# A change to a kernel

A Trainium2 kernel in Tile. Each change is traced through the code before it is run; then its result is given, and at the end why.

## The inputs

From the reference program:

~~~python
D_MODEL = 1024
BATCH = 1
SEQ = 128
DEPTH = 4
DEC_BATCH = 1
DEC_SEQ = 1024
PAST_LEN = 256
GRID_W = 64
N_MIXERS = 3
N_HYENA = (DEPTH + 2) // 3
N_MLA = (DEPTH + 1) // 3
N_RWKV = DEPTH // 3
DEEPNORM_ALPHA = (2.0 * DEPTH) ** 0.25
DEEPNORM_BETA = (8.0 * DEPTH) ** -0.25
LN_EPS = 1e-5
RMS_EPS = 1e-6
HY_WIDTH = D_MODEL
HY_BANDS = 16
HY_EMB = 1 + 2 * HY_BANDS
HY_FFN = 64
HY_DECAY_MIN = -math.log(1e-2) / 1.5
HY_DECAY_MAX = -math.log(1e-2) / 0.3
MLA_HEADS = 16
MLA_Q_RANK = 256
MLA_KV_RANK = 128
MLA_NOPE_DIM = 64
MLA_ROPE_DIM = 32
MLA_V_DIM = 64
ROPE_BASE = 10000.0
Q_BLOCK = 128
RW_HEAD_DIM = 64
RW_HEADS = D_MODEL // RW_HEAD_DIM
RW_DECAY_LORA = 64
RW_A_LORA = 64
RW_GN_EPS = 64e-5
kernel_name = 'hybrid_hyena_mla_rwkv7_diffusion_step'
~~~

The reference program's inputs, by name, type and shape:

~~~text
x_prompt: float32 [1, 128, 1024]
x_sample: float32 [1, 1024, 1024]
cache_mla_ckv: float32 [1, 1, 256, 128]
cache_mla_kpe: float32 [1, 1, 256, 32]
state_rwkv: float32 [1, 1, 2, 16, 64, 64]
c: float32 [1, 1024]
c_ctx: float32 [1024]
mod_w: float32 [4, 1024, 3072]
mod_b: float32 [4, 3072]
ln_g: float32 [4, 1024]
ln_b: float32 [4, 1024]
hy_w_in: float32 [2, 1024, 4096]
hy_conv_w: float32 [2, 3, 3072]
hy_conv_b: float32 [2, 3072]
hy_ffn_w1: float32 [2, 33, 64]
hy_ffn_b1: float32 [2, 64]
hy_ffn_w2: float32 [2, 64, 64]
hy_ffn_b2: float32 [2, 64]
hy_ffn_w3: float32 [2, 64, 2048]
hy_ffn_b3: float32 [2, 2048]
hy_freq: float32 [2, 2, 64]
hy_decay: float32 [2, 2, 1024]
hy_skip: float32 [2, 1024]
hy_w_out: float32 [2, 1024, 1024]
mla_w_in: float32 [1, 1024, 1440]
mla_q_norm: float32 [1, 256]
mla_kv_norm: float32 [1, 128]
mla_w_q_up: float32 [1, 256, 1536]
mla_w_kv_up: float32 [1, 128, 2048]
mla_w_out: float32 [1, 1024, 1024]
rw_mu: float32 [1, 6, 1024]
rw_w_in: float32 [1, 4, 1024, 1024]
rw_w0: float32 [1, 2, 1024]
rw_w1: float32 [1, 2, 1024, 64]
rw_w2: float32 [1, 2, 64, 1024]
rw_a0: float32 [1, 2, 1024]
rw_a1: float32 [1, 2, 1024, 64]
rw_a2: float32 [1, 2, 64, 1024]
rw_k_k: float32 [1, 1024]
rw_k_a: float32 [1, 1024]
rw_r_k: float32 [1, 16, 64]
rw_gn_g: float32 [1, 1024]
rw_gn_b: float32 [1, 1024]
rw_w_out: float32 [1, 1024, 1024]
~~~

## The kernel

This version passes the check below. Parts that the changes do not touch are left out, as marked.

~~~python
import math
from contextlib import ExitStack
import numpy as np
import concourse.bass as bass
import concourse.tile as tile
from concourse import mybir
from concourse.masks import make_identity
F32 = mybir.dt.float32
F32R = mybir.dt.float32r
F16 = mybir.dt.float16
AF = mybir.ActivationFunctionType
ALU = mybir.AluOpType
AX = mybir.AxisListType
# ... lines 14 to 16 left out
P = 128
# ... lines 18 to 21 left out
T = LS + LP
GRP = 384
NG = T // GRP
NT = T // P
# ... lines 26 to 39 left out
def dft_constants():
# ... lines 41 to 47 left out
    c0 = np.cos(w * 16 * np.outer(b, h))
# ... lines 49 to 90 left out
def hyena_positions():
    feats, ts = [], []
# ... lines 93 to 130 left out
        same = row // (2 * m) == colm // (2 * m)
# ... lines 132 to 145 left out
def weave(*jobs):
    for _ in woven(*jobs):
        pass
def woven(*jobs):
    jobs = [[j, 1.0, 0] if not isinstance(j, tuple) else [j[0], float(j[1]), 0] for j in jobs]
# ... lines 151 to 160 left out
    gens, live = list(gens), []
# ... lines 162 to 173 left out
def part_gen(gen, steps):
    for _ in range(steps):
        try:
            next(gen)
        except StopIteration:
            return
        yield
# ... lines 181 to 183 left out
NHP = 13
NM = 36
# ... lines 186 to 188 left out
class Prog:
    def __init__(self, ctx, tc, A, O):
# ... lines 191 to 195 left out
        self.wp = pool("wp", 2)
        self.mp = pool("mp", 2)
        self.dp = pool("dp", 1, space=DRAM)
        self.ps = pool("ps", 1, space=PSUM)
        self.set_banks()
        nc = self.nc
        self.ident = self.cp.tile([P, P], F32, name="ident")
        make_identity(nc, self.ident)
        self.ones = self.cp.tile([P, P], F32, name="ones")
# ... lines 205 to 213 left out
        for ts, b in kinds.items():
            turn = [b, 0]
            self.banks.update((t, turn) for t in ts.split("_"))
    def psum(self, tag):
        kind = self.banks[tag]
        b = kind[0][kind[1] % len(kind[0])]
        kind[1] += 1
        return self.ps.tile([P, 512], F32, tag=f"b{b}", name=f"ps_{tag}", bufs=1)
    def mm3(self, ps, lh, ll, rh, rl, start, stop):
        mm = self.nc.tensor.matmul
        mm(ps, lh, rh, start=start, stop=False)
        mm(ps, lh, rl, start=False, stop=False)
        mm(ps, ll, rh, start=False, stop=stop)
# ... lines 227 to 285 left out
    def mod_fast(self, i):
# ... lines 287 to 298 left out
        for part in range(4):
# ... lines 300 to 309 left out
            rows[part] = self.mp.tile([2, 512], F32, tag="mprod", name="mrow", bufs=1)
# ... lines 311 to 331 left out
    def next_group(self, i):
        if i % 3 == 2:
            self.h32.append(self.hp.tile([P, KC, GRP], F32, tag="big", name="h32"))
# ... lines 335 to 407 left out
    def dense_jobs(self, jobs, free=False):
# ... lines 409 to 425 left out
    def boundary(self, i, w_out, y_src, last):
# ... lines 427 to 429 left out
        with tc.tile_pool(name="bd", bufs=1, reuse_waits="tile") as pool:
# ... lines 431 to 512 left out
    def wout_half(self, w_out, half, turns=True):
# ... lines 514 to 518 left out
        for q in range(4):
            cols, src = slice(q * P, (q + 1) * P), slice(half * 512 + q * P, half * 512 + (q + 1) * P)
# ... lines 521 to 534 left out
    def load_cst(self, r, k, pool, bufs, raw=False):
# ... lines 536 to 551 left out
    def stage1_odd(self, xo, out, pool, w):
# ... lines 553 to 555 left out
        M, Ad, Su = ALU.mult, ALU.add, ALU.subtract
# ... lines 557 to 585 left out
    def stage1_even(self, xe, out, pool, w):
# ... lines 587 to 589 left out
        M, Ad, Su = ALU.mult, ALU.add, ALU.subtract
        A, B = [], []
        for a in range(4):
            x = new()
            tt(x, xe(a), xe(a + 4), Ad)
            A.append(x)
# ... lines 596 to 603 left out
        for a in range(4):
            x = new()
            tt(x, xe(a), xe(a + 4), Su)
            B.append(x)
# ... lines 608 to 616 left out
    def stage1_inv(self, u, out, pool, w):
# ... lines 618 to 620 left out
        M, Ad, Su = ALU.mult, ALU.add, ALU.subtract
        R = lambda r: u(r, 0)
        I = lambda r: u(r, 1)
# ... lines 624 to 679 left out
        mr, nr = new(), new()
        tt(mr, R(1), R(7), Su)
        tt(nr, R(3), R(5), Su)
        p1, p3 = new(), new()
        stt(p1, nr, TT, mr, op0=M, op1=Ad)
        stt(p3, mr, TT, nr, op0=M, op1=Su)
# ... lines 686 to 700 left out
    def sine(self, ps, w, freq, fb, y, k):
        nc = self.nc
        nc.scalar.activation(y, ps, AF.Identity, scale=freq, bias=fb)
        magic = 12582912.0
        nc.vector.tensor_scalar(k, y, 1.0 / (2 * math.pi), magic, op0=ALU.mult, op1=ALU.add)
# ... lines 706 to 708 left out
        nc.vector.scalar_tensor_tensor(y, k, -hi, y, op0=ALU.mult, op1=ALU.add)
        nc.vector.scalar_tensor_tensor(y, k, -lo, y, op0=ALU.mult, op1=ALU.add)
        nc.vector.tensor_scalar(y, y, 3.1415925, -3.1415925, op0=ALU.min, op1=ALU.max)
        nc.scalar.activation(w, y, AF.Sin)
    def features(self, j, pool, fd):
# ... lines 714 to 717 left out
        for k in range(2):
            nc.vector.tensor_tensor(fb[:, k:k + 1], small[:, k:k + 1], small[:, 2 + k:3 + k], ALU.mult)
# ... lines 720 to 724 left out
        def part(c):
            c0 = c * 512
            n = min(512, NPOS - c0)
            feat = pool.tile([HY_EMB, 512], F32, tag="fe", name="feat", bufs=3)[:, :n]
            nc.sync.dma_start(feat, A["feat"][:, c0:c0 + n])
            yield
            h = feat
            for k, w in enumerate((w1, w2)):
# ... lines 733 to 742 left out
            for k, x in enumerate((hi, lo)):
# ... lines 744 to 750 left out
        yield from pipelined(part(c) for c in (0, 2, 1, 3, 4))
    def filters(self, j, pool):
# ... lines 753 to 764 left out
        def weights(q):
# ... lines 766 to 769 left out
            cs = slice(q * UNIT, (q + 1) * UNIT)
            for d in range(2):
                wc = slice(d * D + q * UNIT, d * D + (q + 1) * UNIT)
# ... lines 773 to 780 left out
        def taps(q, s):
# ... lines 782 to 785 left out
            def tap(a):
# ... lines 787 to 791 left out
                for d in range(2):
                    self.mm3(ps[:, d], fe[:, d, 0], fe[:, d, 1], h[:, d], l[:, d], True, True)
                    t = (8 * d + a) if a < 8 else 16 + d
                    nc.scalar.activation(win[:, d], dec[:, d], AF.Exp, scale=tneg[:, t:t + 1])
                yield
                tm = self.mp.tile([P, 2, UNIT], F32, tag="modw", name="tm", bufs=2) if a < 8 else pr
                v.tensor_tensor(tm, ps, win, ALU.mult)
# ... lines 799 to 813 left out
        def spectrum(q, r, src):
# ... lines 815 to 824 left out
            for part in range(2):
                for k in range(2):
                    mh, ml = m[2 * part + k]
                    self.mm3(ps[:, part], mh, ml, sh[:, k], sl[:, k], k == 0, k == 1)
# ... lines 829 to 841 left out
        for q in range(NU):
            if q + 1 < NU:
                st.append(dict(w=weights(q + 1)))
            res, spec = residues(q, st[q]), spectra(q, st[q])
            yield from part_gen(res, 4)
            yield from woven((res, 4), (part_gen(spec, 4), 4))
            yield from woven((spec, 9), *([(taps(q + 1, st[q + 1]), 11)] if q + 1 < NU else []))
    def hyena(self, i, j, lead, rest):
# ... lines 850 to 860 left out
        def conv3(col, dst, then):
            s = {}
            def evac(g, ps):
# ... lines 864 to 870 left out
                for lo, hi in ((g * GRP, min((g + 1) * GRP, LS)), (LS, T)) if g == NG - 1 else (
# ... lines 872 to 875 left out
                    nc.scalar.activation(d[:, lo + z:hi + z], src, AF.Identity,
                                         scale=cw[:, 1, col:col + 1], bias=cw[:, 3, col:col + 1])
            def done():
                up, d = s["up"], s["dst"]
                for k, off in ((0, 0), (2, 2)):
                    v.scalar_tensor_tensor(d, up[:, off:off + W], cw[:, k, col:col + 1], d, op0=ALU.mult, op1=ALU.add)
# ... lines 882 to 886 left out
        def jobs_vx(q):
# ... lines 888 to 891 left out
            def times(b):
                return lambda x1: v.tensor_tensor(vxs[q][:, b], vxs[q][:, b], x1, ALU.mult)
            r = []
            for b in range(2):
                r.append(conv3(16 + 2 * q + b, lambda b=b: dst(b), lambda d: None))
                r.append(conv3(8 + 2 * q + b, row, times(b)))
            return r
        def jobs_gate(b):
            s = {}
            late = b >= GATES[0]
            def times(lo, hi):
                x0, z = s["x0"], s["z"]
                for lo, hi, o in ((lo, min(hi, LS), 0), (max(lo, LS), hi, 1)):
                    if lo < hi:
                        v.tensor_tensor(z[:, lo:hi], z[:, lo:hi], x0[:, lo + o:hi + o], ALU.mult)
            def evac(g, ps):
                if g == 0:
                    s["z"] = row()
                gs = slice(g * GRP, (g + 1) * GRP)
# ... lines 911 to 923 left out
        def blocks(q, pool):
# ... lines 925 to 927 left out
            for a in (8, 0, 2, 4, 6):
                ps = self.psum("tp")
                n = 1 if a == 8 else 2
                for c in range(n):
                    o = LS + 1 if a == 8 else (a + c) * P
                    for b in range(2):
                        nc.tensor.transpose(ps[:, (2 * c + b) * P:(2 * c + b + 1) * P], vx[:, b, o:o + P], self.ident)
# ... lines 935 to 937 left out
        def conv_long(q, keep, pool, xt, xp):
# ... lines 939 to 943 left out
            def residue(r):
# ... lines 945 to 956 left out
                for part in range(2):
                    for k in range(nk):
                        mh, ml = m[nk * part + k]
                        self.mm3(vp[:, part * UNIT:(part + 1) * UNIT], mh, ml, sh[:, k], sl[:, k],
# ... lines 961 to 965 left out
                for k in range(2):
                    v.tensor_tensor(m[:, k].rearrange("p c n -> p (c n)"), vp, kt[:, k * UNIT:(k + 2) * UNIT], ALU.mult)
# ... lines 968 to 979 left out
                elif r < 8:
# ... lines 981 to 1006 left out
        jobs, steps = [], []
        b = 0
        for q, n in enumerate(GATES):
# ... lines 1010 to 1014 left out
            steps.append(3 * len(new))
        dense = self.dense_jobs(jobs)
        with tc.tile_pool(name="hf", bufs=1, reuse_waits="tile") as fpool:
            self.set_banks(mm=(0, 1, 2), tp_ax_ft_sp=(3, 4, 5, 6, 7))
            flt = self.filters(j, fpool)
            if i == self.first:
                weave((part_gen(lead, 22), 22), (part_gen(flt, FLA), FLA))
                def begin():
                    for n in (4, 4, 3):
                        yield from part_gen(lead, n)
                        yield from part_gen(dense, 1)
                weave((begin(), 14), (part_gen(flt, FLT), FLT))
                steps[0] -= NG
            weave((flt, FLX - (FLT + FLA if i == self.first else 0)), (part_gen(dense, steps[0]), steps[0]))
# ... lines 1029 to 1032 left out
        for q in range(NU):
            xt, xp = blocks(q, keep)
            weave((conv_long(q, keep, wpool, xt, xp), LQ[q]), (part_gen(dense, steps[q + 1]), steps[q + 1]),
                  (part_gen(rest, 12 if q < NU - 1 else 99), 12))
        pools.close()
        self.set_banks()
        def load_y(t, ks, yh, yl):
            ts = slice(t * P, (t + 1) * P)
            y, g = (self.wp.tile([P, KC, P], F32, tag=tag, name=tag)[:, ks] for tag in ("wh", "wl"))
            for dst, src in ((y, ycd), (g, gd)):
                nc.sync.dma_start(dst, src[ks, :, ts].rearrange("k p n -> p k n"))
            v.tensor_tensor(y, y, g, ALU.mult)
            self.split(yh, yl, y, v)
        return load_y
    def mla(self, i, rest):
# ... lines 1048 to 1067 left out
        tp = tmp.enter_context(tc.tile_pool(name="ml0", bufs=1, reuse_waits="tile"))
# ... lines 1069 to 1076 left out
        weave(part_gen(dense, MZ))
        wh = tp.tile([P, KC, 416], F32R, name="wqh")
        wl = tp.tile([P, KC, 416], F32R, name="wql")
        for c0 in range(0, 416, P):
            n = min(P, 416 - c0)
            self.load_split(wh[:, :, c0:c0 + n], wl[:, :, c0:c0 + n], w_in[:, c0:c0 + n])
        kraw = tp.tile([P, NT, 32], F32, name="kraw")
        kvrow = tp.tile([P, P], F32, name="kvrow")
        nc.sync.dma_start(kvrow, A["mla_kv_norm"].partition_broadcast(P))
        def latents():
            for t in range(NT):
# ... lines 1088 to 1096 left out
                for c, n in ((0, 256), (1, P)):
                    nc.vector.tensor_scalar(ss[:, c:c + 1], ss[:, c:c + 1], 1.0 / n, RMS_EPS, op0=ALU.mult, op1=ALU.add)
# ... lines 1099 to 1101 left out
                nc.vector.tensor_scalar(qn[:, :256], ps[:, :256], ss[:, 0:1], None, op0=ALU.mult)
                nc.vector.tensor_scalar(qn[:, 256:], ps[:, 256:384], ss[:, 1:2], None, op0=ALU.mult)
                nc.vector.tensor_copy(kraw[:, t], ps[:, 384:416])
                if t == NT - 1:
                    co = tp.tile([P, P], F32, name="ckv_out")
                    nc.vector.tensor_tensor(co, qn[:, 256:], kvrow, ALU.mult)
                    nc.sync.dma_start(O["new_ckv"], co)
                    nc.sync.dma_start(O["new_kpe"], kraw[:, t])
                pt = self.psum("tp")
                for c in range(3):
                    nc.tensor.transpose(pt[:, c * P:(c + 1) * P], qn[:, c * P:(c + 1) * P], self.ident)
                for c in range(3):
                    src = pt[:, c * P:(c + 1) * P]
                    hi, lo = ((x[:, c, t * P:(t + 1) * P] for x in qT) if c < 2 else
                              (x[:, 256 + t * P:256 + (t + 1) * P] for x in cT))
                    nc.scalar.activation(hi, src, AF.Copy, scale=gq[:, c:c + 1])
                    nc.vector.scalar_tensor_tensor(lo, src, gq[:, c:c + 1], hi, op0=ALU.mult, op1=ALU.subtract)
                yield
        weave(latents())
        for t in range(2):
# ... lines 1122 to 1124 left out
            pt = self.psum("tp")[:, :P]
            nc.tensor.transpose(pt, cc, self.ident)
            hi, lo = (x[:, t * P:(t + 1) * P] for x in cT)
            nc.scalar.copy(hi, pt)
            nc.vector.tensor_tensor(lo, pt, hi, ALU.subtract)
        rk = tp.tile([P, 2, NT - 1, 32], F32, name="rk")
        nc.sync.dma_start(rk, A["rope_k"])
        rt = tp.tile([P, NT - 1, 32], F32, name="rt")
        ks = kraw[:, :NT - 1]
        nc.vector.tensor_tensor(kr[:, 2:10, 64:], ks, rk[:, 0], ALU.mult)
        for d0, s0 in ((0, 8), (8, 0), (16, 24), (24, 16)):
            nc.vector.tensor_tensor(rt[:, :, d0:d0 + 8], ks[:, :, s0:s0 + 8], rk[:, 1, :, d0:d0 + 8], ALU.mult)
        nc.vector.tensor_tensor(kr[:, 2:10, 64:], kr[:, 2:10, 64:], rt, ALU.add)
        nc.vector.tensor_copy(kr[:, 10, 64:], kraw[:, NT - 1])
        tmp.close()
        pool = pools.enter_context(tc.tile_pool(name="ml", bufs=1, reuse_waits="tile"))
        q32 = pool.tile([96, T], F32, name="q32")
        KH = [pool.tile([P, 2, NK * P], F32R, name=f"kh{b}") for b in range(3)]
        scale = 96.0 ** -0.5
        pairs, qhs = {}, {}
        def early():
            for c0 in range(0, NK, 4):
                n = min(4, NK - c0)
                pt = self.psum("tp")
                for c in range(n):
                    nc.tensor.transpose(pt[:96, c * P:(c + 1) * P], kr[:, c0 + c], self.ident)
                for kh in KH:
                    hi, lo = (kh[64:96, e, c0 * P:(c0 + n) * P] for e in range(2))
                    nc.scalar.copy(hi, pt[64:96, :n * P])
                    nc.vector.tensor_tensor(lo, pt[64:96, :n * P], hi, ALU.subtract)
                yield
            for kh in KH:
                nc.scalar.activation(kh[96:97, 0], kr.rearrange("p a b -> p (a b)")[96:97, 0:1].broadcast_to([1, NK * P]),
                                     AF.Identity, scale=0.0, bias=1.0)
# ... lines 1159 to 1162 left out
        def pair_weights(p):
            wkr = pool.tile([P, 2, P], F32, tag="wraw", name="wkr")
# ... lines 1165 to 1167 left out
            pairs[p] = [wk]
        def pair_values(p):
            wk, vp = pairs[p][0], self.big([P, NK - 1, 288], "vv")
            last = self.mp.tile([P, 1, 288], F32R, tag=f"macc{p % 2}", name="vl", bufs=1)
            pairs[p].append([vp[:, t] for t in range(NK - 1)] + [last[:, 0]])
            for x in (vp, last):
                n = x.shape[1]
                nc.gpsimd.tensor_copy(x[:, :, 128:160], self.ones[:, :32].unsqueeze(1).broadcast_to([P, n, 32]))
            for t0, n in ((0, 4), (4, 4), (8, 2), (NK - 1, 1)):
                ps = self.psum("kq")
                for o in range(n):
                    t = slice((t0 + o) * P, (t0 + o + 1) * P)
# ... lines 1180 to 1182 left out
                dst = vp[:, t0:t0 + n] if t0 < NK - 1 else last
# ... lines 1184 to 1189 left out
            wqr = pool.tile([P, 2, P], F32, tag="wraw", name="wqr")
# ... lines 1191 to 1194 left out
        def queries(wq, g, n=GRP):
            ps = self.psum("kq")[:, :n]
            gs = slice(g * GRP, g * GRP + n)
# ... lines 1198 to 1200 left out
        def turn(u):
            for x in range(2):
                wq = query_weights(8 + 2 * u + x)
                for g in range(NG):
                    n = min(LS - g * GRP, GRP)
                    rs = slice(g * GRP, g * GRP + n)
                    if x == 0:
                        ps, gs = queries(wq, g)
                        nc.vector.tensor_tensor(turned[:, rs], ps[:, :n], rope[:, 0, rs], ALU.mult)
                        if n < GRP:
                            nc.scalar.copy(turned[:, LS:], ps[:, n:])
                    else:
                        ps, _ = queries(wq, g, n)
                        rt = pool.tile([P, GRP], F32, tag="rt", name="rt")[:, :n]
                        nc.vector.tensor_tensor(rt, ps, rope[:, 1, rs], ALU.mult)
                        nc.gpsimd.tensor_tensor(turned[:, rs], turned[:, rs], rt, ALU.add)
                    yield
        def keys(h):
            kh, wk = KH[h % 3], pairs[h // 2][0]
            for c0, n in ((0, 512), (512, 512), (1024, NK * P - 1024)):
                ps = self.psum("kq")[:64, :n]
                self.mm3(ps, wk[0][:, h % 2, :64], wk[1][:, h % 2, :64], cT[0][:, c0:c0 + n], cT[1][:, c0:c0 + n],
                         True, True)
                hi, lo = kh[:64, 0, c0:c0 + n], kh[:64, 1, c0:c0 + n]
# ... lines 1225 to 1227 left out
        def head_prep(h):
            e = h % 2
            ts = slice(h % 4 * 32, h % 4 * 32 + 32)
            if e:
                nc.sync.dma_start(q32[64:], turned[ts])
            else:
                if h:
                    pair_weights(h // 2)
                yield from pair_values(h // 2)
                wq = query_weights(h // 2)
            qh = self.big([P, 2, T], "qh")
            rows = {g: q32[:, g * GRP:(g + 1) * GRP] for g in range(NG)}
            def both(g):
                ps, gs = queries(wq, g)
                rows[g] = pool.tile([96, GRP], F32, tag="qe", name="qe", bufs=2)
                nc.sync.dma_start(rows[g][64:], turned[ts, gs])
                nc.scalar.copy(rows[g][:64], ps[:64])
                nc.scalar.copy(q32[:64, gs], ps[64:])
            def halves(g):
                gs = slice(g * GRP, (g + 1) * GRP)
                self.split(qh[:96, 0, gs], qh[:96, 1, gs], rows[g])
            kh = keys(h) if h > 1 else iter(())
            for step in (kh, (both, 0), kh, (halves, 0), kh, (both, 1), (halves, 1), (both, 2), (halves, 2)):
                if step is kh:
                    next(kh, None)
                elif e == 0 or step[0] is not both:
                    step[0](*step[1:])
                yield
            qhs[h] = qh
            if h % 4 == 3 and h < H - 1:
                yield from turn(h // 4 + 1)
# ... lines 1259 to 1278 stand in the diff
            x = [self.wp.tile([P, 1024], F32R, tag=tag, name=tag) for _ in range(2)]
            rings.append([y[:, z * 512:(z + 1) * 512] for y in x for z in range(2)])
        def scores(h, q0, nq, t, *_):
            kh, qh = KH[h % 3], qhs[h]
            ks, qs = slice(t * P, (t + 1) * P), slice(q0, q0 + nq)
            s = self.psum("st")[:, :nq]
            nc.tensor.matmul(s, kh[:97, 0, ks], qh[:97, 0, qs], start=True, stop=False)
            nc.tensor.matmul(s, kh[:96, 0, ks], qh[:96, 1, qs], start=False, stop=False)
            nc.tensor.matmul(s, kh[:96, 1, ks], qh[:96, 0, qs], start=False, stop=True)
            return s
        def values_hi(g, t, first, last, ph):
# ... lines 1290 to 1300 stand in the diff
            h, nq = g["h"], g["nq"]
            if first:
                g["b"] = self.psum("pb")[:, :nq]
            c0 = 64 + h % 2 * 32
            nc.tensor.matmul(g["b"], pairs[h // 2][1][t][:, c0:c0 + P], pl, start=first, stop=last)
        def attend():
            tiles = [(h, q0, nq, t, t == k0, t == k1 - 1) for h in range(H) for q0, nq, k0, k1 in
                     ((0, 512, 0, 10), (512, 512, 0, 10), (LS, P, 10, 11)) for t in range(k0, k1)]
            ahead = [scores(*x) for x in tiles[:2]]
            his, los = [], []
            for i in range(len(tiles) + 3):
                if i < len(tiles):
                    h, q0, nq, t, first, last = tiles[i]
                    if h % 2 == 0 and q0 == 0 and first:
                        oT = outs[:, h // 2 % 2]
                        ri = pool2.tile([P, 2, NT], F32, tag="ri", name="ri", bufs=2)
                    if first:
                        sz = None
                        if h % 2:
                            sz = pool2.tile([P, 512], F32, tag="szl", name="szl", bufs=2)[:, :nq]
                            nc.sync.dma_start(sz, szd[h // 2, :, q0:q0 + nq])
                        g = dict(h=h, q0=q0, nq=nq, sz=sz, oT=oT, ri=ri,
                                 sm=pool2.tile([P, 512], F32, tag="sm", name="sm", bufs=3)[:, :nq])
                    s = ahead.pop(0)
                    ph, pl = (x[i % 4][:, :nq] for x in rings)
                    nc.scalar.activation(ph, s, AF.Exp, scale=scale)
                    nc.scalar.activation(s, s, AF.Exp, scale=scale)
                for due, products in ((his, values_hi), (los, values_lo)):
                    while due and due[0][0] <= i:
                        products(*due.pop(0)[1:])
                yield
                if i < len(tiles):
                    nc.vector.tensor_tensor(pl, s, ph, ALU.subtract)
# ... lines 1334 to 1340 stand in the diff
                    if i + 2 < len(tiles):
                        ahead.append(scores(*tiles[i + 2]))
                    his.append((i + 1 + first, g, t, first, last, ph))
                    los.append((i + 2 + first, g, t, first, last, pl))
                for x in list(later):
                    if next(x, True):
                        later.remove(x)
                if i < len(tiles) and last and q0 == LS:
                    del qhs[h]
                yield
        def finish(g):
            h, q0, nq, sm, sz, oT, ri = (g[x] for x in ("h", "q0", "nq", "sm", "sz", "oT", "ri"))
            e, nb, qs = h % 2, nq // P, slice(q0, q0 + nq)
            mrow, arow = slice(e * 64, e * 64 + 64), slice(64 - e * 64, 128 - e * 64)
            srow = slice(64 - e * 32, 65 - e * 32)
            nc.scalar.copy(oT[mrow, qs], g["a"][arow])
            nc.vector.tensor_tensor(oT[mrow, qs], g["a"][mrow], oT[mrow, qs], ALU.add)
            yield False
            low = self.mp.tile([P, 512], F32, tag="modw", name="low", bufs=2)[:, :nq]
            nc.scalar.copy(low, g["b"])
            yield False
            nc.gpsimd.tensor_tensor(sm[srow], sm[srow], low[srow], ALU.add)
            nc.gpsimd.tensor_tensor(oT[mrow, qs], oT[mrow, qs], low[mrow], ALU.add)
            yield False
            yield False
            ps = self.psum("fn")
            for c in range(nb):
                nc.tensor.matmul(ps[:, c:c + 1], sm[:, c * P:(c + 1) * P], self.ones[:, 0:1], start=True, stop=True)
            yield False
            nc.vector.reciprocal(ri[:, e, q0 // P:q0 // P + nb], ps[:, :nb])
            if e == 0:
                return
            rx = pool2.tile([P, 4, 2, 64], F32, tag="rx", name="rx")
            nc.scalar.copy(rx[:, :nb], ri[:, :, q0 // P:q0 // P + nb].rearrange("p e c -> p c e").unsqueeze(3)
                           .broadcast_to([P, nb, 2, 64]))
            yield False
            pb = self.psum("fn")
            for c in range(nb):
                nc.tensor.transpose(pb[:, c * P:(c + 1) * P], rx[:, c].rearrange("p e n -> p (e n)"), self.ident)
            yield False
            nc.vector.tensor_tensor(oT[:, qs], pb[:, :nq], oT[:, qs], ALU.mult)
            nc.gpsimd.tensor_tensor(oT[:, qs], oT[:, qs], sz, ALU.mult)
            nc.sync.dma_start(yd[h // 2, :, qs], oT[:, qs])
        self.set_banks(mm=(0, 1, 2), tp=(3, 4), ax=(5,), kq=(6, 7))
        weave((part_gen(dense, 3 * KC - MZ - 2), 3 * KC - MZ - 2), (rest, 48), (early(), NE))
        weave((dense, 2), (head_prep(0), NHP))
# ... lines 1387 to 1403 stand in the diff
                    jobs.append((head_prep(h + 2), NHP))
                if h == H - 1:
                    heads.close()
                    jobs.append((self.wout_half(A["mla_w_out"], 0, False), 4))
                weave(*jobs)
            weave(run)
            for x in later:
                weave(x)
        self.set_banks()
        pools.close()
        return self.y_loader(yd)
    def rwkv(self, i, rest):
        nc, A, O, tc = self.nc, self.A, self.O, self.tc
        v_, g_, s_ = nc.vector, nc.gpsimd, nc.scalar
        M, Ad, Su = ALU.mult, ALU.add, ALU.subtract
        half = [slice(0, 64), slice(64, 128)]
        rvk = self.dp.tile([KC, P, 3, T], F32, name="rvk")
        ctd, bkd = (self.dp.tile([KC, P, 2, NCH * P], F32, name=n) for n in ("ctd", "bkd"))
        vtd = self.dp.tile([KC, 2, 64, NCH, 64], F32, name="vtd")
        zd, bvd, yd = (self.dp.tile([KC, P, T], F32, name=f"{n}d{i}") for n in ("z", "bv", "y"))
        pools = ExitStack()
        keep = pools.enter_context(tc.tile_pool(name="rwk", bufs=1, reuse_waits="tile"))
        vec = keep.tile([P, KC, 15], F32, name="rvec")
        nc.sync.dma_start(vec, A["rw_vec"])
        cst = keep.tile([P, 2, P], F32, name="rwc")
# ... lines 1429 to 1439 left out
        def head_rsqrt(squares, scale, bias, pool):
            sums = []
            for g in range(NG):
# ... lines 1443 to 1447 left out
                s_.activation(rs, ps, AF.Sqrt, scale=scale, bias=bias)
                v_.reciprocal(rs, rs)
                sums.append(rs)
                yield None, None
            for g, rs in enumerate(sums):
# ... lines 1453 to 1455 left out
                for o in range(3):
                    nc.tensor.transpose(pb[:, o * P:(o + 1) * P],
                                        rx[:, 2 * o:2 * o + 2].rearrange("p a b -> p (a b)"), self.ident)
                yield g, pb
        grp = [slice(g * GRP, (g + 1) * GRP) for g in range(NG)]
# ... lines 1461 to 1467 left out
        mixed = [self.big([P, KC, GRP], "mx") for _ in range(3)]
        mixed += [pool.tile([P, KC, GRP], F32R, name=f"mx{n}") for n in range(3)]
# ... lines 1470 to 1475 left out
        slot = lambda n: mixed[2 * where[n]:2 * where[n] + 2]
# ... lines 1477 to 1482 left out
        def mix(n):
# ... lines 1484 to 1486 left out
            for k0 in range(0, KC, 2):
                ks = slice(k0, k0 + 2)
# ... lines 1489 to 1494 left out
                else:
                    u, d = room("mix"), room("nb")
                    neighbours(d, h, g, ks)
                    for k in range(2):
                        s_.activation(u[:, k], h[:, k], AF.Copy, scale=mus[:, 1, k0 + k, m:m + 1])
# ... lines 1500 to 1503 left out
        def differences():
            for g in range(NG):
                for k0 in range(0, KC, 2):
                    ks = slice(k0, k0 + 2)
# ... lines 1508 to 1524 left out
        def dense(jobs):
            nxt, later = self.load_w(jobs[0][0]), None
            for n, (_, mi, evac) in enumerate(jobs):
# ... lines 1528 to 1542 left out
        def lora(mi, name, fn):
            hid = [pool.tile([P, T], F32R, name=f"{name}{n}") for n in range(2)]
            def evac(g, ps):
                x = row()
                s_.activation(x, ps, fn)
                for n, h in enumerate(half):
# ... lines 1549 to 1551 left out
        def lora2_weights(name, b):
            raw = self.wp.tile([P, 4, P], F32, tag="wraw", name="w2r")[:, :2]
            for h in half:
                nc.sync.dma_start(raw[h], A[f"rw_{name}2"][:, b * P:(b + 1) * P].rearrange("(n r) c -> r n c", n=2))
            hi, lo = (pool2.tile([P, 2, P], F32R, tag=f"w2{name}{n}", name="w2") for n in "hl")
# ... lines 1557 to 1564 left out
        ajob, ahid = lora(3, "a", AF.Copy)
# ... lines 1566 to 1571 left out
        def evac_v(b, g, ps):
# ... lines 1573 to 1575 left out
            def turn():
                pt = self.psum("tp")[:, :GRP]
                for x in range(3):
                    nc.tensor.transpose(pt[:, x * P:(x + 1) * P], o[:, x * P:(x + 1) * P], self.ident)
                vt = row()
                s_.copy(vt, pt)
                vt = vt.rearrange("p (o e x) -> p o e x", e=2, x=64)
                for x, h in enumerate(half):
# ... lines 1584 to 1586 left out
        def evac_k(b, g, ps):
# ... lines 1588 to 1590 left out
            s_.activation(sq, ps, AF.Square, scale=vec[:, b, 4:5])
# ... lines 1592 to 1597 left out
        def evac_z(b, g, ps):
            o, th = row(), row()
            s_.activation(th, ps, AF.Tanh, scale=0.5)
            s_.activation(o, ps, AF.Copy, scale=0.5)
            v_.scalar_tensor_tensor(o, th, 1.0, o, op0=Ad, op1=M)
            nc.sync.dma_start(zd[b, :, grp[g]], o)
        jobs = project(0, 0, evac_r) + [wjob] + project(2, 2, evac_v) + [ajob]
# ... lines 1605 to 1607 left out
        def rows_of(b):
            if b in (0, 1, 2, 4):
                bs = slice(b, b + max(b, 1))
# ... lines 1611 to 1613 left out
            for g in range(NG):
# ... lines 1615 to 1618 left out
                ct, bk = (pool2.tile([P, 2, 6, 2, 64], F32, tag="rows", name=t, bufs=3) for t in ("ct", "bk"))
# ... lines 1620 to 1623 left out
                for n in range(2):
                    s_.activation(W[:, n, :, 1:], c3(lora2(w2[0], whid, g, n)), AF.Tanh, scale=0.5,
# ... lines 1626 to 1633 left out
                for o in range(3):
                    nc.tensor.transpose(pb[:, o * P:(o + 1) * P], rx[:, 2 * o:2 * o + 2].rearrange("p a b -> p (a b)"),
                                        self.ident)
                kk = row2()
                v_.scalar_tensor_tensor(kk, k, vec[:, b, 4:5], pb, op0=M, op1=M)
                for n in range(2):
                    s_.activation(an[:, n], c3(lora2(w2[1], ahid, g, n)), AF.Tanh, scale=0.5,
                                  bias=hka[:, b, 4 + n:5 + n])
                yield
                s_.activation(wcs[:, b].rearrange("p (d c) -> p d c", d=2)[:, :, 6 * g:6 * g + 6], W[:, :, :, 64], AF.Exp,
                              scale=-cdec / 2)
                ei = [self.mp.tile([P, 512], F32, tag=f"macc{n}", name="ei", bufs=1)[:, :6 * 65] for n in range(2)]
                ei = [x.rearrange("p (c t) -> p c t", t=65) for x in ei]
                s_.activation(ei[0], W[:, 0], AF.Exp, scale=cdec / 2)
                last = ei[1][:, :, 64:65]
                g_.tensor_copy(last, W[:, 1, :, 64:65])
                g_.tensor_tensor(W[:, 1], last.broadcast_to([P, 6, 65]), W[:, 1], Su)
                s_.activation(ei[1], W[:, 1], AF.Exp, scale=cdec / 2)
                s_.activation(W, W, AF.Exp, scale=-cdec / 2)
                s_.activation(kd, an, AF.Identity, scale=hka[:, b, 0:1], bias=hka[:, b, 1:2])
# ... lines 1654 to 1659 left out
                cs = slice(6 * g * P, (6 * g + 6) * P)
# ... lines 1661 to 1678 left out
        weave((part_gen(run, DS), DS), (differences(), 12), (part_gen(rest, 4), 4))
        mix_ahead(-1)
        weave((part_gen(run, 6 * KC + 6 - DS), 6 * KC + 6 - DS), (rest, 44))
        mtmp.close()
        pool2 = tmp.enter_context(tc.tile_pool(name="rw2", bufs=1, side="right", reuse_waits="tile"))
        rst = pool2.tile([P, 6 * 65], F32, name="rst")
        nc.sync.dma_start(rst, A["rw_reset"].partition_broadcast(P))
        row2 = lambda: self.mp.tile([P, 512], F32, tag="modw", name="row", bufs=2)[:, :GRP]
        norms = pool2.tile([P, KC, NCH], F32, name="norms")
        weave(part_gen(run, 4))
        weave((run, 6 * KC - 4), (chain_gens(*(rows_of(b) for b in range(KC))), 9 * KC))
# ... lines 1690 to 1694 left out
        v_.tensor_copy(c16[:, :P], self.ident)
        v_.tensor_scalar(c16[:, P:], self.ident, 2.0, None, op0=M)
# ... lines 1697 to 1725 left out
        def strided(x, first, second, n, m):
            return AP(x.tensor, x.offset + first, [x.ap[0], [second, 2], [2 * m, n * 32 // m], [1, m]])
# ... lines 1728 to 1731 left out
        def pair_out(b):
# ... lines 1733 to 1743 left out
            for g, pb in head_rsqrt(squares, 1.0 / 64, eps[:, 1:2], pool):
                if g is not None:
                    gs = grp[g]
                    bz = self.wp.tile([P, D], F32, tag="wh", name="bz")[:, :2 * GRP].rearrange("p (x t) -> p x t", x=2)
                    for x, src in enumerate((bvd, zd)):
# ... lines 1749 to 1758 left out
        def seg_load(w):
# ... lines 1760 to 1763 left out
            for e, h in enumerate(half):
                nc.sync.dma_start(flat(CT[h, e, :n2]), chunks(ctd[b].rearrange("p d x -> p (d x)"), h, n, of, ob))
            nc.sync.dma_start(flat(BK[:, :n2]), chunks(bkd[b].rearrange("p d x -> p (d x)"), slice(0, P), n, of, ob))
        def seg_values(w):
# ... lines 1768 to 1770 left out
            for e, h in enumerate(half):
                src = vtd[b, e].rearrange("p c x -> p (c x)")
                for d, o in enumerate((of, ob)):
                    (nc.sync if w > 1 else nc.scalar).dma_start(SV[e][half[1 - e], d * n:d * n + n].rearrange("p j x -> p (j x)"),
                                      src[:, o:o + 64 * n])
                if q == 0:
                    for d, j in enumerate((0, n2 - 1)):
# ... lines 1778 to 1781 left out
        def seg_prep(sg, w, st):
# ... lines 1783 to 1789 left out
            for d in range(2):
                js = slice(d * n, d * n + n)
                mk = mask[:, d:d + 1].broadcast_to([P, n, P])
                ups, lows = bank("sc", P), bank("sc", P)
                for c in range(n):
                    for e, h in enumerate(half):
# ... lines 1796 to 1801 left out
                for e, h in enumerate(half):
# ... lines 1803 to 1810 left out
        def seg_inverse(sg, w, st):
# ... lines 1812 to 1845 left out
            for lv in range(4):
# ... lines 1847 to 1866 left out
                for e, h in enumerate(half):
                    for d in range(2):
                        js = slice(d * n, d * n + n)
# ... lines 1870 to 1872 left out
                if lv >= 2 and 4 * (lv - 2) < n2:
                    pt = self.psum("tp")
                    js = slice(4 * (lv - 2), 4 * (lv - 2) + 4)
                    for j in range(4):
                        nc.tensor.transpose(pt[:, j * P:(j + 1) * P], BK[:, js.start + j], self.ident)
                    pt = pt.rearrange("p (j t) -> p j t", t=P)
                    s_.copy(BT[:, js, half[0]], pt[:, :, half[0]])
                    for e, h in enumerate(half):
                        s_.copy(BT[half[1 - e], js, half[1]], pt[h, :, half[1]])
# ... lines 1882 to 1891 left out
        def seg_chain(b, sg, w, st):
# ... lines 1893 to 1897 left out
            if q:
                for e, h in enumerate(half):
                    s_.copy(SV[e][h, 0:n2:n2 - 1], carry[b][h])
            py = bank(pys)
            for l in range(n):
                jj = (l, n2 - 1 - l)
                jsl = slice(jj[0], jj[1] + 1, jj[1] - jj[0])
# ... lines 1905 to 1907 left out
                for x, j in enumerate(jj):
                    for e, h in enumerate(half):
                        nc.tensor.matmul(px[h, x], CT[:, e, j, 0:64], SV[e][:, j], start=True, stop=True)
                tot = pool.tile([P, 2, 64], F32, tag="tot", name="tot", bufs=3)
                for e, h in enumerate(half):
                    g_.tensor_tensor(tot[h], SV[e][h, jsl], wc[h].unsqueeze(2).broadcast_to([64, 2, 64]), M)
                X = [pool.tile([P, 2, 64], F16, tag=f"X{x}", name="X", bufs=3) for x in "hl"]
                s_.copy(X[0], px[:, :2])
                v_.tensor_tensor(X[1], px[:, :2], X[0], Su)
                for x, j in enumerate(jj):
                    for e, h in enumerate(half):
# ... lines 1919 to 1921 left out
                for x, j in enumerate(jj):
                    nc.tensor.matmul(pu[:, x], bq[:, j], X[0][:, x], start=True, stop=False)
                    nc.tensor.matmul(pu[:, x], bc[:, j], X[0][:, x], start=False, stop=False)
                    nc.tensor.matmul(pu[:, x], bq[:, j], X[1][:, x], start=False, stop=True)
# ... lines 1926 to 1930 left out
                for x, j in enumerate(jj):
                    for e, h in enumerate(half):
# ... lines 1933 to 1935 left out
                for x, j in enumerate(jj):
# ... lines 1937 to 1939 left out
                    for e, h in enumerate(half):
# ... lines 1941 to 1943 left out
                for x, j in enumerate(jj):
                    for e, h in enumerate(half):
# ... lines 1946 to 1963 left out
        def stages(w):
# ... lines 1965 to 1968 left out
            if w in chains:
                jobs.append((chains.pop(w), 2 * size(w)))
            if within(w + 1):
                chains[w + 1] = seg_chain(*work[w + 1], w + 1, states[(w + 1) % 6])
                jobs.append((part_gen(chains[w + 1], 2 * size(w + 1)), 2 * size(w + 1)))
            if w + 2 in inverses:
                jobs.append((inverses.pop(w + 2), 7))
            if w + 3 in inverses:
                jobs.append((part_gen(inverses[w + 3], 7), 7))
            if within(w + 4):
                inverses[w + 4] = seg_inverse(work[w + 4][1], w + 4, states[(w + 4) % 6])
                jobs.append((part_gen(inverses[w + 4], 7), 7))
            if within(w + 5):
                jobs.append((seg_prep(work[w + 5][1], w + 5, states[(w + 5) % 6]), 4))
# ... lines 1983 to 1993 left out
        for w in range(-5, len(work)):
            jobs = stages(w) + [(outputs(3), 3)]
            if w == len(work) - 2:
                early.close()
                jobs.append((self.wout_half(A["rw_w_out"], 0, False), 4))
            weave(*jobs)
            if within(w + 6):
                seg_load(w + 6)
            if w >= 0 and work[w][1][3] == 3:
                side.append(pair_out(work[w][0]))
        for x in side:
            weave(x)
# ... lines 2006 to 2015 left out
def build(tc, A, O, layers=(0, 1, 2, 3)):
    with ExitStack() as ctx:
        p = Prog(ctx, tc, A, O)
        p.setup_cond()
        first, last = layers[0], layers[-1]
        p.first = first
        lead = p.first_h()
        for i in layers:
            j = i // 3
            parts = [(i, n) for n in (4, 5)] + [(i + 1, n) for n in range(4) if i != last]
# ... lines 2026 to 2029 left out
            else:
                weave(lead)
# ... lines 2032 to 2034 left out
            p.boundary(i, w_out, y, i == last)
# ... lines 2036 to 2087 left out
~~~

## The check

Each version is built for the chip and then run in the instruction-level simulator with its race detector on. The run must end, and the outputs must be finite and agree with the reference within bounds. A version can fail by a data race, a semaphore race, a deadlock, NaN or inf, wrong values, a read of memory that it has not written, or a refusal by the build. The simulator fills memory that was never written with NaN and refuses most reads of bytes that still belong to an earlier tile. Tile gives a tile its slot at its first write; tiles of one tag take their slots in the order in which the code first writes them, while other ready work may be reordered; a deadlock over slots is found when the kernel is built.

## Change 1, to the kernel above

~~~diff
--- before.py
+++ after.py
@@ -1259,20 +1259,24 @@
         def maxima(h):
             qh, kh = qhs[h], KH[h % 3]
             mx = pool.tile([P, NT, 3], F32, tag="mx", name="mx")
-            for t in range(NT):
-                for j, (c0, n) in enumerate(((0, 512), (512, 512), (1024, 256)) if t < NT - 1 else ((1280, P),)):
-                    ps = self.psum("pj")[:, :n]
-                    nc.tensor.matmul(ps, qh[:96, 0, t * P:(t + 1) * P], kh[:96, 0, c0:c0 + n], start=True, stop=True)
-                    nc.vector.tensor_reduce(mx[:, t, j:j + 1], ps, AX.X, ALU.max)
-                    yield
-            mn = pool.tile([P, NT], F32, tag="mn", name="mn")
-            nc.vector.tensor_reduce(mn[:, :NT - 1], mx[:, :NT - 1], AX.X, ALU.max, negate=True)
-            nc.vector.tensor_scalar(mn[:, NT - 1:], mx[:, NT - 1, 0:1], -1.0, None, op0=ALU.mult)
-            pt = self.psum("kq")[:NT, :P]
-            nc.tensor.transpose(pt, mn, self.ident)
-            mr = pool.tile([NT, P], F32R, tag="mr", name="mr")
-            nc.scalar.copy(mr, pt)
-            nc.sync.dma_start(qh[96:97, 0].rearrange("p (t n) -> p t n", t=NT).bitcast(F32), mr.bitcast(F32))
+            for part, ts in enumerate((range(4), range(4, NT))):
+                for t in ts:
+                    for j, (c0, n) in enumerate(((0, 512), (512, 512), (1024, 256)) if t < NT - 1 else ((1280, P),)):
+                        ps = self.psum("pj")[:, :n]
+                        nc.tensor.matmul(ps, qh[:96, 0, t * P:(t + 1) * P], kh[:96, 0, c0:c0 + n], start=True, stop=True)
+                        nc.vector.tensor_reduce(mx[:, t, j:j + 1], ps, AX.X, ALU.max)
+                        yield
+                n = len(ts)
+                mn = pool.tile([P, n], F32, tag=f"mn{part}", name="mn")
+                nc.vector.tensor_reduce(mn[:, :4], mx[:, ts.start:ts.start + 4], AX.X, ALU.max, negate=True)
+                if part:
+                    nc.vector.tensor_scalar(mn[:, 4:], mx[:, NT - 1, 0:1], -1.0, None, op0=ALU.mult)
+                pt = self.psum("kq")[:n, :P]
+                nc.tensor.transpose(pt, mn, self.ident)
+                mr = pool.tile([n, P], F32R, tag=f"mr{part}", name="mr")
+                nc.scalar.copy(mr, pt)
+                qs = slice(ts.start * P, ts.stop * P)
+                nc.sync.dma_start(qh[96:97, 0, qs].rearrange("p (t n) -> p t n", t=n).bitcast(F32), mr.bitcast(F32))
         later = []
         rings = []
         for tag in ("wh", "wl"):
@@ -1290,11 +1294,8 @@
             h, nq = g["h"], g["nq"]
             if first:
                 g["a"] = self.psum("pa")[:, :nq]
-            c0, r0 = h % 2 * 160, 64 - h % 2 * 32
-            vv = pairs[h // 2][1][t]
-            nc.tensor.matmul(g["a"], vv[:, c0:c0 + P], ph, start=first, stop=last)
-            if t % 2 and t > 1:
-                nc.tensor.matmul(g["b"], one_col[:, 96 - r0:224 - r0], ph, start=False, stop=False)
+            c0 = h % 2 * 160
+            nc.tensor.matmul(g["a"], pairs[h // 2][1][t][:, c0:c0 + P], ph, start=first, stop=last)
             if last:
                 later.append(finish(g))
         def values_lo(g, t, first, last, pl):
@@ -1334,7 +1335,7 @@
                     p32 = ph.bitcast(F32)
                     if first and last:
                         nc.gpsimd.tensor_copy(g["sm"], p32)
-                    elif t == 1 or not first and t % 2 == 0:
+                    elif not first:
                         nc.gpsimd.tensor_tensor(g["sm"], before if t == 1 else g["sm"], p32, ALU.add)
                     if first:
                         before = p32
@@ -1387,17 +1388,16 @@
         side.close()
         krs.close()
         pool2 = pools.enter_context(tc.tile_pool(name="ma", bufs=1, reuse_waits="tile"))
-        one_col = pool2.tile([P, 192], F32R, name="one_col")
-        for c in (0, 64):
-            nc.scalar.activation(one_col[:, c:c + P], self.ident, AF.Copy, scale=0.0)
-        nc.scalar.copy(one_col[:, 96:97], self.ones[:, 0:1])
         outs = self.hp.tile([P, 2, T], F32, tag="big", name="oT")
         self.set_banks(pj=(0, 1), st=(2, 3, 4), kq_fn=(5,), pa=(6,), pb=(7,))
-        weave((maxima(0), NM), (head_prep(1), NHP))
+        first = maxima(0)
+        weave((part_gen(first, 13), 13), (head_prep(1), NHP))
         run = attend()
         with tc.manual_schedule(engines={mybir.EngineType.PE}):
             for h in range(H):
                 jobs = [(part_gen(run, 42), 42)]
+                if h == 0:
+                    jobs.append((first, 45))
                 if h + 1 < H:
                     jobs.append((maxima(h + 1), NM))
                 if h + 2 < H:
~~~

### Trace

1. The hunks, in order.
 - `maxima`: two parts, `range(4)` and `range(4, NT)`; new tags `mn0`, `mn1`, `mr0`, `mr1`; one `mx` tile under tag `mx` as before; PSUM `pj` and `kq`; row 96 of `qh` written by two DMAs.
 - `values_hi`: the `one_col` matmul into `g["b"]` goes.
 - `attend`: `g["sm"]` now takes every `t`.
 - Set-up: `one_col` goes; `maxima(0)` is held in `first`, advanced 13 steps, and the rest becomes a job `(first, 45)` in the `h == 0` weave, beside `run` and `maxima(1)`.

2. Numbers. T = LS + LP; tiles `(0,512)`, `(512,512)`, `(LS,P)` give LS = 1024 and T = 1152, so NT = 9 and NG = 3. Keys: `range(10,11)` is the last tile, so NK = 11. `maxima` yields 8·3 + 1 = 25 times. NM = 36 is more than 25, but it is passed as a job's number and the generator simply ends early.

3. The split itself. Part 0: `ts.start` = 0, n = 4, `mn` is [128,4], and the reduce covers `mx[:, 0:4]`. Part 1: `ts` = 4..8, n = 5, `mn[:, :4]` comes from `mx[:, 4:8]` and `mn[:, 4:]` is one column from `mx[:, 8, 0:1]`. All five columns are written before the transpose. The transposes give [4,128] and [5,128] in bank 5; `qs` is 0:512 and 512:1152, which matches n·128. The `mx` columns never written, `mx[:, 8, 1:3]`, are not read either. The new tags cost roughly 1 KiB, which is small.

4. Does row 96 exist before `scores` reads it? `part_gen(first, 13)` makes twelve yields for t = 0..3; the thirteenth `next` runs the part 0 tail, its DMA to `qh[96:97, 0, 0:512]`, and the t = 4, j = 0 matmul and reduce. The first scores use q0 = 0, so queries 0:512 are there. Tile 10 (q0 = 512) is asked for at i = 8, about the eighteenth step of `run`. `first` needs 13 more `next` calls, and at 45 against 42 it would be through near `run` step 13. The weave's own lines are left out, but the given numbers put the DMA ahead of that read in the code.

5. Row sums. Previously odd t > 1 went through PE into `g["b"]`. Now t = 1 computes `before + p32` into `sm`, and t = 2..9 add `p32` to `sm`: all ten counted once. For the single tile t = 10, `first and last` copies. In `finish`, `low[srow]` still brings the low part, from `values_lo`'s own start and stop. No remaining printed line names `one_col`. `first` inside `attend` is a local loop name, so the generator of the same name is not disturbed. The sums hold.

6. Two `maxima` generators live at once. In the `h == 0` weave the jobs are `run` (42), `first` (45), `maxima(1)` (36) and `head_prep(2)` (13). `first` has t = 4 j = 1,2, t = 5..7 (nine) and t = 8 (one) left: 12 matmuls with 12 reduces into its `mx`, then the final reads of `mx` in the part 1 tail. Interleaved by those numbers, `first` finishes at 13/45 = 0.29 of the weave, when `maxima(1)` has made about 10 steps. So `maxima(1)` starts well before `first` ends.

7. Is `mx` able to hold both? It is `pool.tile([P, NT, 3], F32, tag="mx", name="mx")`, and `pool` is opened with `bufs=1`: one slot. The slot belongs to head 0's `mx` until all accesses to it are done, including the 12 reduces still to come and the part 1 `tensor_reduce` and `tensor_scalar`. Head 1's `mx` takes its slot at its first write, the `nc.vector.tensor_reduce(mx[:, t, j:j + 1], ps, AX.X, ALU.max)` of t = 0, j = 0. That write must therefore wait for the end of head 0's part 1.

8. Can head 0's part 1 finish while that write waits? VectorE work may be reordered, so head 0's reduces can pass the blocked one. PE cannot: the weave sits inside `tc.manual_schedule(engines={mybir.EngineType.PE})`, which keeps PE in the code's order. Trace `pj=(0, 1)`, one slot per bank tag, handed out alternately. Suppose `first` takes bank 1 for t = 4, j = 1; head 1's first matmul takes bank 0, and its reduce is blocked on `mx`, so bank 0 stays held. The next `pj` call takes bank 1 and drains if it is head 0's. The call after that takes bank 0 again and must wait for head 1's reduce. Whichever head it belongs to, it comes at most two `pj` calls after the blocked one, with about ten of head 0's matmuls still behind it on PE.

9. The cycle: matmul into bank 0 waits for head 1's first reduce; that reduce waits for the `mx` slot; the slot waits for head 0's later reduces; these wait for head 0's later matmuls; these stand behind the waiting matmul in PE's fixed order. Would exchanging the banks break it? No: with only two, alternation returns to the held bank in two calls. Would a freer PE order break it? Tiles of one bank tag must also be first written in code order, so later `pj` tiles in that bank remain behind it.

10. Remaining places. `mn0`, `mr0` and their companions also have one slot each and are shared by both heads, but head 1 reaches them only after its twelfth yield, by when `first` would have ended. `kq_fn` on bank 5 adds short-lived users only. In later iterations one `maxima` runs alone, so `mx` is not contested there.

11. Weighing. The arithmetic, the row 96 timing and the sums stand. The overlap of `first` with `maxima(1)` on the single `mx` slot, with PE in code order and two `pj` banks, makes a closed wait that does not depend on timing. The left-out weave code would have to run `first` to its end before starting `maxima(1)` to avoid it, against the numbers it is given. Forecast: the build should find a deadlock over slots.

Verdict before the run: it deadlocks (chance of passing: 6 in 100).

### Result

The version deadlocked.

~~~text
DeadlockException: Deadlock detected!
Tile wraw_18156 (needed by I-18157, InstDMACopy from kernel.py::234) is waiting for a slot of tag 'wraw' (without tag= or offset=, a tile's tag is its name) of pool 'wp' (bufs=2); all of that tag's slots are held by wraw_18088, wraw_18092.
Tile szl_12276 (needed by I-12277, InstDMACopy from kernel.py::1322) is waiting for a slot of tag 'szl' (without tag= or offset=, a tile's tag is its name) of pool 'ma' (bufs=2); all of that tag's slots are held by szl_11877, szl_12083.
Tile vl_12357 (needed by I-12359, InstTensorCopy from kernel.py::1175) is waiting for a slot of tag 'macc0' of pool 'mp' (bufs=1); all of that tag's slots are held by vl_11169.
Tile vl_13222 (needed by I-13224, InstTensorCopy from kernel.py::1175) is waiting for a slot of tag 'macc1' of pool 'mp' (bufs=1); all of that tag's slots are held by vl_11426.
Tile wqr_12291 (needed by I-12292, InstDMACopy from kernel.py::1191) is waiting for a slot of tag 'wraw' of pool 'ml' (bufs=1); all of that tag's slots are held by wqr_12197.
Tile qe_11848 (needed by I-11849, InstDMACopy from kernel.py::1243) is waiting for a slot of tag 'qe' (without tag= or offset=, a tile's tag is its name) of pool 'ml' (bufs=2); all of that tag's slots are held by qe_11665, qe_11805.
Tile wqu_12199 (needed by I-12201, InstTensorCopy from kernel.py::228) is waiting for a slot of tag 'wquh' of pool 'ml' (bufs=1); all of that tag's slots are held by wqu_11624.
Tile mx_11399 (needed by I-11402, InstTensorReduce from kernel.py::1267) is waiting for a slot of tag 'mx' (without tag= or offset=, a tile's tag is its name) of pool 'ml' (bufs=1); all of that tag's slots are held by mx_11327.
Tile ps_pj_11411 (needed by I-11412, InstMatmult from kernel.py::1266) is waiting for a slot of tag 'b0' of pool 'ps' (bufs=1); all of that tag's slots are held by ps_pj_11400.
If the tiles on a line above must be live at the same time, raise bufs= for their tag or give some of them another tag.
[cut]
~~~

## Trying a fix

Steps 7 to 9 found this. `mx_11327`, head 0's, holds the only `mx` slot; head 1's first reduce needs `mx_11399`. Its matmul's `ps_pj_11400` therefore keeps `b0`, where `ps_pj_11411` waits. Head 1 needs a second slot, so that both heads can stay woven together.

~~~diff
--- before.py
+++ after.py
@@ -1259,5 +1259,5 @@
         def maxima(h):
             qh, kh = qhs[h], KH[h % 3]
-            mx = pool.tile([P, NT, 3], F32, tag="mx", name="mx")
+            mx = pool.tile([P, NT, 3], F32, tag="mx", name="mx", bufs=2)
             for part, ts in enumerate((range(4), range(4, NT))):
                 for t in ts:
~~~

Head 1's first reduce gets its own slot, drains `b0`, and PE moves on. Head 2 reuses head 0's slot only in the next weave, after `first` has ended. The `mn` and `mr` tags are reached by head 1 later than head 0's uses. The slot adds 108 bytes per partition before padding and the change added one 512-byte `mr` tag, while `one_col` gave back 768. The left-out weave code and the space total remain the risks. Chance of passing: 87 in 100.

The patched version passed the check.

The pass confirms that a second `mx` slot ends the wait; the patched version was not run on a chip. It cures the fault, keeps all of the change with `first` and `maxima(1)` woven together, and gives up only the added slot's space. `mn0`, `mn1`, `mr0` and `mr1` keep one slot each.

## Why change 1 failed

The deciding rule, from the code and the message: a one-slot tag cannot serve two live tiles when the older one's last accesses sit behind the younger one's wait. Here `manual_schedule` fixes PE's order, so those accesses could not be moved ahead. A freer PE order would still leave the later tiles of a bank tag behind the waiting one, because tiles of one tag are first written in code order. Before the change, `weave((maxima(0), NM), (head_prep(1), NHP))` ended head 0's `maxima` before the loop, and one slot was enough.

On a chip. The build stops while the instructions are being ordered, so no program exists and nothing reaches a chip.

The trace in hindsight. The forecast was right, and steps 7 to 9, which decided it, hold. Step 8's supposition about the banks fits the message.

Steps 4, 6 and 10 rested on the left-out weave code, taking the job numbers as rates. The failed build settles that head 1's first reduce came before head 0 was done with `mx`. It said nothing of the row 96 timing and the row sums; the patched version keeps those lines and passed, which bears out both as the check sees them.

To carry over. When a generator that used to be drained is carried into a weave beside another instance of itself, list every one-slot tag both use, and check whether the older instance's remaining accesses stand behind something that the younger one holds, such as a bank here, through a fixed engine order or through the order of first writes within one tag.
